# A change to a kernel

A Trainium2 kernel in Tile for eight cores. Each change is traced through the code before it is run; then its result is given, and at the end why.

## The inputs

From the reference program:

~~~python
D_MODEL = 1024
BATCH = 1
SEQ = 512
DEPTH = 2
N_EVEN = (DEPTH + 1) // 2
N_ODD = DEPTH // 2
EPS = 1e-6
S5_WIDTH = D_MODEL // 2
S5_GROUP = 16
S5_GROUPS = S5_WIDTH // S5_GROUP
S5_STATE = 64
DT_MIN = 1e-3
DT_MAX = 1e-1
SWA_HEADS = 8
SWA_HEAD_DIM = 64
SWA_WIDTH = SWA_HEADS * SWA_HEAD_DIM
DILATED_CONFIGS = ((128, 1), (512, 4), (2048, 16))
SWA_BLOCK = 128
ROPE_THETA = 10000.0
EVEN_IN = S5_WIDTH + 3 * SWA_WIDTH
EVEN_MIX = S5_WIDTH + SWA_WIDTH
MLSTM_HEADS = 8
MLSTM_HEAD_DIM = D_MODEL // MLSTM_HEADS
MLSTM_WIDTH = MLSTM_HEADS * MLSTM_HEAD_DIM
MLSTM_CHUNK = 64
CONV_WIDTH = 4
ODD_IN = 4 * MLSTM_WIDTH + 2 * MLSTM_HEADS
MLP_HIDDEN = 4 * D_MODEL
kernel_name = 'hybrid_s5_dilated_swa_mlstm_trunk'
~~~

The reference program's inputs, by name, type and shape, before any split over the cores:

~~~text
x: bfloat16 [1, 512, 1024]
norm_mix_g: bfloat16 [2, 1024]
norm_mlp_g: bfloat16 [2, 1024]
mlp_w1: bfloat16 [2, 1024, 4096]
mlp_w2: bfloat16 [2, 4096, 1024]
ev_w_in: bfloat16 [1, 1024, 2048]
s5_a_re: bfloat16 [1, 32, 64]
s5_a_im: bfloat16 [1, 32, 64]
s5_log_dt: bfloat16 [1, 32]
s5_b_re: bfloat16 [1, 32, 64, 16]
s5_b_im: bfloat16 [1, 32, 64, 16]
s5_c_re: bfloat16 [1, 32, 16, 64]
s5_c_im: bfloat16 [1, 32, 16, 64]
s5_d: bfloat16 [1, 512]
s5_w_glu: bfloat16 [1, 512, 512]
swa_q_g: bfloat16 [1, 64]
swa_k_g: bfloat16 [1, 64]
ev_w_out: bfloat16 [1, 1024, 1024]
od_w_in: bfloat16 [1, 1024, 4112]
od_b_gates: bfloat16 [1, 16]
od_conv_w: bfloat16 [1, 4, 2048]
od_conv_b: bfloat16 [1, 2048]
od_head_g: bfloat16 [1, 1024]
od_w_out: bfloat16 [1, 1024, 1024]
~~~

## The kernel

This version passes the check below. Parts that the changes do not touch are left out, as marked.

~~~python
import math
import numpy as np
import ml_dtypes
import concourse.bass as bass
from concourse import mybir
ALL = ("core_a", "core_b", "hbm")
AF = mybir.ActivationFunctionType
OP = mybir.AluOpType
F32 = mybir.dt.float32
BF = mybir.dt.bfloat16
AX = mybir.AxisListType
# ... lines 12 to 17 stand in the diff
        "mlp_w2": (None, ALL, None),
        "s5_a_re": (None, ALL, None),
        "s5_a_im": (None, ALL, None),
        "s5_log_dt": (None, ALL),
        "s5_b_re": (None, ALL, None, None),
# ... lines 23 to 25 left out
        "s5_d": (None, ALL),
        "s5_w_glu": (None, None, ALL),
        "od_head_g": (None, ALL),
    }
def _tables():
    ident = np.eye(128)
    p = np.arange(128)[:, None]
    j = np.arange(512)[None, :]
    mult = lambda d: ((d >= 0) & (d <= 128)) * 1.0 + ((d >= 0) & (d % 4 == 0)) * 1.0 + ((d >= 0) & (d % 16 == 0)) * 1.0
# ... lines 35 to 43 left out
    blk = (np.arange(128)[:, None] // 64 == np.arange(128)[None, :] // 64) / 64.0
    inv = 10000.0 ** (-np.arange(0, 64, 2) / 64.0)
    ang = inv[np.arange(128) % 32][:, None] * np.arange(512)[None, :]
    tb = np.concatenate([ident, rot, blk], axis=1).astype(ml_dtypes.bfloat16)
    tm = np.concatenate([mb, ctr], axis=1).astype(ml_dtypes.bfloat16)
    um = np.where(f < p, 1e30, 0.0)
    idx = np.concatenate([np.arange(9), 8.0 * np.arange(1, 65)])[None, :] * np.ones((128, 1))
# ... lines 51 to 53 left out
def kernel(tc, ins, outs):
    nc = tc.nc
    out = outs[0]
    V, S, G, T, SY = nc.vector, nc.scalar, nc.gpsimd, nc.tensor, nc.sync
    tbl_b, tbl_m, tbl_i, tbl_f = _tables()
    tb_d = nc.inline_tensor(tbl_b, name="ktb")
# ... lines 60 to 62 left out
    pid = nc.sync.partition_id()
    with tc.sbuf_pool(name="sb", bufs=1) as sb, tc.psum_pool(name="pp", bufs=1) as pp:
        cnt = [0]
        PERS = ("ye", "xn", "xs", "r", "ln", "sq", "xf", "tt", "rl", "h")
        cur = [sb]
        def open_pool(name):
# ... lines 69 to 75 stand in the diff
                return sb.tile(shape, dt, name=f"{nm}{cnt[0]}", tag=nm, bufs=SHARED[nm])
            pool = sb if nm in PERS else cur[0]
            return pool.tile(shape, dt, name=f"{nm}{cnt[0]}")
# ... lines 79 to 128 stand in the diff
        um, idx = idt[:, 0:128], idt[:, 128:201]
        DEP = mybir.DependencyInfo(mybir.DependencyClass.Sync, mybir.DependencyReason.DATA)
        chain = []
        def load(o, i, after=None, depth=3):
            d = SY.dma_start(out=o, in_=i)
            if after is not None:
                tc.add_manual_dep(d.ins, after.ins.name, DEP, reason="phase gate")
            if len(chain) >= depth:
# ... lines 137 to 146 stand in the diff
                load(w1[:, h * 2:(h + 1) * 2], ins["mlp_w1"][l, h * 256:(h + 1) * 256, :].rearrange("(k p) f -> p k f", p=128), after)
            return w1
        def load_w2(l, after):
            w2 = st([128, 4, 1024], BF, "w2_")
# ... lines 151 to 157 stand in the diff
        onesm = sb.tile([128, 128], BF, name="onesm")
        V.memset(onesm[:], 1.0 / 128.0)
        epsb = sb.tile([128, 1], F32, name="epsb")
        V.memset(epsb[:], EPS)
        lneps = sb.tile([128, 1], F32, name="lneps")
        V.memset(lneps[:], math.log(EPS))
        on32 = sb.tile([128, 128], F32, name="on32")
        G.memset(on32[:], 1.0)
        def coll(o, i, **kw):
            with tc.collective(replica_groups=GROUPS, shared_outs=[o], sems=1) as cc:
                (recv,) = cc.sems
                inc = cc.remote_dma_broadcast_einops(o, i, remote_sem=recv, **kw)
                cc.wait_inc(recv, inc, acquire=[o])
        def fold_gain(E, w, gi, a=0, b=8):
            shape = [128, b - a] + list(w.shape[2:])
            g = gbf[:, gi, a:b]
# ... lines 174 to 179 stand in the diff
            p = ps((128, 64))
            for k in range(8):
                T.matmul(p[:], ones[:], sq[:, k, :], start=(k == 0), stop=(k == 7))
            ln = st([128, 64], F32, "ln")
            S.activation(out=ln[:], in_=p[:], func=AF.Ln, scale=1.0 / 1024, bias=epsb[:])
            r = st([128, 64], F32, "r")
            S.activation(out=r[:], in_=ln[:], func=AF.Exp, scale=power)
# ... lines 187 to 209 stand in the diff
            return p.rearrange("p (r f) -> p r f", r=8)
        xbd = st([128, 2, 2, 8, 64], BF, "xbd")
        clb = st([128, 2, 2, 9, 64], BF, "clb")
        G.memset(xbd[:], 0.0)
# ... lines 214 to 259 stand in the diff
        V.tensor_scalar(out=ph[:, 1], in0=ph[:, 0], scalar1=0.25, scalar2=None, op0=OP.add)
        rd = st([128, 2, 2, 73], F32, "rd")
        MAGIC = 12582912.0
# ... lines 263 to 290 stand in the diff
        V.tensor_mul(kr[:], kr[:], k2[:])
        k3, k4 = st([128, 2], F32, "k3"), st([128, 2], F32, "k4")
        V.tensor_mul(k3[:], li, a32[:, 0, :])
        V.tensor_mul(k4[:], lr1[:], a32[:, 1, :])
        V.tensor_sub(ki[:], k3[:], k4[:])
        V.tensor_mul(ki[:], ki[:], k2[:])
        def cmul(E, orr, oi, a_r, a_i, b_r, b_i, shape, neg_im=False):
            t = [st(shape, F32, "cm") for _ in range(4)]
            E.tensor_mul(t[0][:], a_r, b_r)
            E.tensor_mul(t[1][:], a_i, b_i)
            E.tensor_sub(orr, t[0][:], t[1][:])
            E.tensor_mul(t[2][:], a_r, b_i)
            E.tensor_mul(t[3][:], a_i, b_r)
            if neg_im:
                E.tensor_add(t[2][:], t[2][:], t[3][:])
                E.tensor_scalar(out=oi, in0=t[2][:], scalar1=-1.0, scalar2=0.0, op0=OP.mult, op1=OP.add)
            else:
                E.tensor_add(oi, t[2][:], t[3][:])
        bb = st([128, 2, 2, 16], F32, "bb")
        bc2 = lambda a: a.unsqueeze(2).broadcast_to([128, 2, 16])
        b32 = st([128, 2, 2, 16], F32, "b32")
        V.tensor_copy(out=b32[:], in_=braw[:])
        cmul(V, bb[:, 0], bb[:, 1], bc2(kr[:]), bc2(ki[:]), b32[:, 0], b32[:, 1], [128, 2, 16])
# ... lines 314 to 337 stand in the diff
            n = 0
            for i in range(2):
                for j in range(2):
                    n += 1
                    T.matmul(o, xbd[:, i, j, lag, :], clb[:, i, j, 0, :], start=(n == 1), stop=(n == 4 and lag > 0))
            if lag == 0:
# ... lines 344 to 387 stand in the diff
        T.matmul(pm[:], blk64, qsq[:], start=True, stop=True)
        pr = ps()
        T.matmul(pr[:], rotg[:], qk[:], start=True, stop=True)
        lnq = cur[0].tile([128, 512], F32, name="lnq", tag="f2", bufs=2)
        S.activation(out=lnq[:], in_=pm[:], func=AF.Ln, bias=epsb[:])
        rsq = lnq
        S.activation(out=rsq[:], in_=lnq[:], func=AF.Exp, scale=-0.5)
        t1 = st([128, 512], F32, "t1")
        V.tensor_mul(t1[:], qk[:], cosg)
        t2 = cur[0].tile([128, 512], F32, name="t2", tag="f2", bufs=2)
        V.tensor_mul(t2[:], pr[:], sinr)
        V.tensor_add(t1[:], t1[:], t2[:])
        qT = st([64, 512], F32, "qT")
        kT = st([64, 512], F32, "kT")
        V.tensor_mul(qT[:], t1[0:64, :], rsq[0:64, :])
        V.tensor_mul(kT[:], t1[64:128, :], rsq[64:128, :])
        pv = ps((128, 4, 128), BF)
# ... lines 405 to 410 stand in the diff
            for j in range(2):
                for l in range(8):
                    T.matmul(pvs[:, i, j, :], wst[:, i, j, l, :], u3[0:64, :, l], start=(l == 0), stop=(l == 7))
        rc = rotc.unsqueeze(1).broadcast_to([128, 2, 2, 64])
        rsn = rots.unsqueeze(1).broadcast_to([128, 2, 2, 64])
        ma, mb_, vm, zz = (st([128, 2, 2, 64], F32, "s5t") for _ in range(4))
# ... lines 417 to 421 left out
        V.tensor_tensor_scan(out=fl(zz[:]), data0=fl(rho[:]), data1=fl(vm[:]), initial=0.0, op0=OP.mult, op1=OP.add)
# ... lines 423 to 428 left out
        py = ps()
# ... lines 430 to 433 left out
        for l in range(8):
            for i in range(2):
                for j in range(2):
                    n += 1
                    T.matmul(py3[:, 1:64, l], clb[:, i, j, l + 1, :], ss[:, i, j, 0:63], start=False, stop=(n == 32), skip_group_check=True)
        ya = st([64, 512], BF, "ya")
        ge = cur[0].tile([64, 512], F32, name="ge", tag="f2", bufs=2)
        S.activation(out=ge[:], in_=py[0:64, :], func=AF.Square)
        V.tensor_scalar(out=ge[:], in0=ge[:], scalar1=0.044715, scalar2=1.0, op0=OP.mult, op1=OP.add)
        V.tensor_mul(ge[:], ge[:], py[0:64, :])
        V.tensor_scalar(out=ge[:], in0=ge[:], scalar1=-27.0, scalar2=None, op0=OP.max)
        S.activation(out=ge[:], in_=ge[:], func=AF.Exp, scale=-2.0 * math.sqrt(2.0 / math.pi))
        S.activation(out=ge[:], in_=ge[:], func=AF.Ln, bias=1.0)
# ... lines 447 to 453 stand in the diff
            kn = (q + 1) * 128
            psc = ps()
            T.matmul(psc[:, 0:kn], qT[:, q * 128:kn], kT[:, 0:kn], start=True, stop=False)
            T.matmul(psc[:, 0:kn], ident, maskb[:, 384 - 128 * q:512], start=False, stop=True)
            V.tensor_reduce(out=negm[:, q:q + 1], in_=psc[:, 0:kn], axis=AX.X, op=OP.max, negate=True)
            pe = st([128, 4, 128], BF, "pe")
            S.activation(out=pe[:, 0:q + 1, :].rearrange("p a b -> p (a b)"), in_=psc[:, 0:kn], func=AF.Exp, bias=negm[:, q:q + 1])
            ppt = ps((128, 4, 128), BF)
            for k in range(q + 1):
                T.transpose(ppt[:, k, :], pe[:, k, :], ident)
            pT = st([128, 4, 128], BF, "pT")
            V.tensor_mul(pT[:, 0:q + 1, :], ppt[:, 0:q + 1, :], ctr[:, 3 - q:4, :])
            for k in range(q + 1):
                T.matmul(po[:, q * 128:kn], va[:, k, :], pT[:, k, :], start=(k == 0), stop=(k == q))
        ye = st([128, 512], BF, "ye")
        rcd = cur[0].tile([128, 512], F32, name="rcd", tag="f2", bufs=2)
        S.activation(out=rcd[0:64, :], in_=po[0:64, :], func=AF.Ln)
        S.activation(out=rcd[64:128, :], in_=rcd[0:64, :], func=AF.Exp, scale=-1.0)
        V.tensor_mul(ye[64:128, :], po[64:128, :], rcd[64:128, :])
        pz = ps()
# ... lines 474 to 491 stand in the diff
                    d = h * 4 + b
# ... lines 493 to 501 stand in the diff
                    mm = T.matmul(v8(pz[m][:]), w1[:, k, m * 128:(m + 1) * 128], rhs(xa, k), start=(k == 0), stop=False)
                    if k + m == 0 and hook:
                        hook(mm)
            hs = []
            for m in range(4):
                for k in range(4, 8):
                    T.matmul(v8(pz[m][:]), w1[:, k, m * 128:(m + 1) * 128], rhs(xa, k), start=False, stop=(k == 7))
                rl = st([128, 512], F32, "rl")
                S.activation(out=rl[:], in_=pz[m][:], func=AF.Relu)
                h = st([128, 512], BF, "h")
                V.tensor_mul(h[:], pz[m][:], rl[:])
                hs.append(h)
            xn = st([128, 8, 64], F32, "xn")
            xs = [st([128, 4, 64], BF, "xs") for _ in range(2)]
            snds, rcvs = [], []
            for hf in range(2):
                snd = st([128, 8, 4, 64], BF, "snd")
                rcvs.append(st([128, 8, 4, 64], BF, "rcv"))
                for b in range(4):
                    d = hf * 4 + b
                    p = ps()
                    for m in range(4):
                        T.matmul(p[:], w2[:, m, d * 128:(d + 1) * 128], hs[m][:], start=(m == 0), stop=(m == 3))
                    if b % 2 == 0:
                        S.activation(out=snd[:, :, b, :], in_=v8(p[:]), func=AF.Copy)
# ... lines 527 to 551 stand in the diff
        wg = st([128, 8, 2], BF, "wg")
        bg = st([128, 1], BF, "bg")
        def load_odd(mm):
            osrc = ins["od_w_in"][0, :, :].rearrange("(k p) c -> p k c", p=128)
            with nc.allow_non_contiguous_dma(reason="gate columns"):
                for i in range(2):
                    load(wg[:, :, i:i + 1], osrc[:, :, bass.ds(pid + 4096 + 8 * i, 1)], mm)
                    load(bg[i * 64:(i + 1) * 64, 0:1], ins["od_b_gates"][0:1, bass.ds(pid + 8 * i, 1)].broadcast_to([64, 1]))
# ... lines 560 to 566 stand in the diff
        for h in range(4):
            fold_gain(V, owin[:, :, h], 2)
# ... lines 569 to 579 stand in the diff
        def inproj(m, a, b):
            for k in range(a, b):
                mm = T.matmul(v8(pj[m][:]), ws[m][:, k, :], rhs(xa2, k), start=(k == 0), stop=(k == 7))
            return mm
# ... lines 584 to 591 left out
        wout_o = st([128, 8, 1024], BF, "wout")
        load_wout(wout_o, ins["od_w_out"][0, :, :], 1, mo)
        w1_1 = load_w1(1, mo)
        w2_1 = load_w2(1, mo)
# ... lines 596 to 598 left out
        S.activation(out=fa[:], in_=gt[64:128, :], func=AF.Abs, bias=bg32[64:128, :])
        S.activation(out=fa[:], in_=fa[:], func=AF.Exp, scale=-1.0)
        S.activation(out=fa[:], in_=fa[:], func=AF.Ln, bias=1.0)
        fm = st([64, 512], F32, "fm")
        V.tensor_scalar(out=fm[:], in0=gt[64:128, :], scalar1=bg32[64:128, :], scalar2=0.0, op0=OP.add, op1=OP.min)
        Fc = st([64, 512], F32, "Fc")
        V.tensor_tensor_scan(out=Fc[:], data0=fm[:], data1=fa[:], initial=0.0, op0=OP.add, op1=OP.subtract)
        ig = st([64, 512], F32, "ig")
        V.scalar_tensor_tensor(out=ig[:], in0=gt[0:64, :], scalar=bg32[0:64, :], in1=Fc[:], op0=OP.add, op1=OP.subtract)
# ... lines 608 to 611 left out
        V.tensor_scalar(out=acol[:], in0=pac[:], scalar1=-0.5 * math.log(128.0), scalar2=None, op0=OP.add)
        Mx = st([128, 512], F32, "Mx")
        V.tensor_tensor_scan(out=Mx[0:64], data0=ig[:], data1=ig[:], initial=0.0, op0=OP.max, op1=OP.max)
        V.tensor_copy(out=Mx[64:128], in_=Mx[0:64])
        Md = st([128, 4, 128], F32, "Md")
        G.tensor_tensor(out=Md[:], in0=Mx[:].rearrange("p (a b) -> p a b", a=4), in1=um.unsqueeze(1).broadcast_to([128, 4, 128]), op=OP.add)
        fmx = st([64, 512], F32, "fmx")
        G.tensor_tensor(out=fmx[:], in0=Fc[:], in1=Mx[0:64], op=OP.add)
        G.tensor_scalar(out=fmx[:], in0=fmx[:], scalar1=-27.0, scalar2=None, op0=OP.max)
        def decays():
# ... lines 622 to 624 left out
            for s in range(4):
                S.activation(out=Dt[s][:, 0:128], in_=Md[:, s, :], func=AF.Exp, scale=-1.0, bias=acol[:, s:s + 1])
            em = st([128, 512], F32, "em")
            for h in range(2):
                S.activation(out=em[h * 64:(h + 1) * 64], in_=fmx[:], func=AF.Exp, scale=-2.0, bias=lneps[0:64, :])
            return Dt, em
        qkT = []
        for i in range(2):
            qp = st([128, 515], BF, "qp")
            V.memset(qp[:, 0:3], 0.0)
            V.tensor_mul(qp[:, 3:515], pj[1 + i][:], rb2)
            p = ps()
# ... lines 637 to 643 stand in the diff
        pv2 = ps((128, 4, 128), BF)
        for t in range(4):
# ... lines 646 to 652 stand in the diff
        G.tensor_scalar(out=og[:], in0=og[:], scalar1=-43.0, scalar2=None, op0=OP.max)
        S.activation(out=og[:], in_=og[:], func=AF.Exp, scale=-1.0)
        S.activation(out=og[:], in_=og[:], func=AF.Ln, bias=1.0)
        pn, pd = ps(), ps()
        pts = []
        for s in range(4):
            w = 512 - 128 * s
            p = ps()
            T.matmul(p[:, 0:w], qkT[1][:, s * 128:(s + 1) * 128], qkT[0][:, s * 128:512], start=True, stop=True)
# ... lines 662 to 667 left out
        for s in range(4):
            w = 512 - 128 * s
            T.matmul(pd[:, s * 128:512], ones[:], pts[s][:, 0:w], start=(s == 0), stop=(s == 3), skip_group_check=True)
        ddn = st([128, 512], F32, "ddn")
        nsq = st([128, 512], BF, "nsq")
        S.activation(out=nsq[:], in_=pn[:], func=AF.Square)
        pms = ps()
        T.matmul(pms[:], onesm[:], nsq[:], start=True, stop=True)
        S.activation(out=ddn[:], in_=pd[:], func=AF.Square, scale=1e-3)
        V.tensor_max(ddn[:], ddn[:], em[:])
        tot = st([128, 512], F32, "tot")
        V.tensor_add(tot[:], pms[:], ddn[:])
        S.activation(out=tot[:], in_=tot[:], func=AF.Ln)
# ... lines 681 to 709 stand in the diff
~~~

## The check

Each version is built for the chip and then run in the instruction-level simulator with its race detector on. The run must end, and the outputs must be finite and agree with the reference within bounds. A version can fail by a data race, a semaphore race, a deadlock, NaN or inf, wrong values, a read of memory that it has not written, or a refusal by the build. The simulator fills memory that was never written with NaN and refuses most reads of bytes that still belong to an earlier tile. Tile gives a tile its slot at its first write; tiles of one tag take their slots in the order in which the code first writes them, while other ready work may be reordered; a deadlock over slots is found when the kernel is built.

## Change 1, to the kernel above

~~~diff
--- before.py
+++ after.py
@@ -12,6 +12,7 @@
 GROUPS = [list(range(8))]
 EPS = 1e-6
 TWO_PI = 6.283185
+SIN_SET = "silu_and_others"
 def input_shard_spec():
     return {
         "mlp_w1": (None, None, ALL),
@@ -69,7 +70,7 @@
             guard = tc.sbuf_pool(name=name, bufs=1, reuse_waits="tile")
             cur[0] = guard.__enter__()
             return guard
-        SHARED = {"xf": 2, "rcv": 2, "xa": 4, "snd": 2, "rcv": 2, "wout": 2, "rl": 2, "h": 4, "tt": 2, "sq": 1, "ln": 1, "r": 4, "xn": 2, "xs": 4, "cm": 4, "w1_": 1, "w2_": 1}
+        SHARED = {"xf": 2, "yr": 1, "rcv": 2, "xa": 4, "snd": 2, "rcv": 2, "wout": 2, "rl": 2, "h": 4, "tt": 2, "sq": 1, "ln": 1, "r": 4, "xn": 2, "xs": 4, "cm": 4, "w1_": 1, "w2_": 1}
         def st(shape, dt=F32, nm="t"):
             cnt[0] += 1
             if nm in SHARED:
@@ -79,50 +80,49 @@
         def ps(shape=(128, 512), dt=F32, tag="ps", bufs=8):
             cnt[0] += 1
             return pp.tile(list(shape), dt, name=f"ps{cnt[0]}", tag=tag, bufs=bufs)
-        nc.scalar.preload_act_table_set("natural_log_exp_and_others")
         tb = sb.tile([128, tbl_b.shape[1]], BF, name="tb")
-        S.dma_start(out=tb[:], in_=tb_d[:, :])
+        SY.dma_start(out=tb[:], in_=tb_d[:, :])
         ev = open_pool("ev")
         xt = st([128, 4, 1024], BF, "xt")
-        for t in range(4):
-            SY.dma_start(out=xt[:, t, :], in_=ins["x"][0, t * 128:(t + 1) * 128, :])
-        prm = st([49, 128], BF, "prm")
+        for t in range(2):
+            SY.dma_start(out=xt[:, 2 * t:2 * t + 2, :], in_=ins["x"][0, t * 256:(t + 1) * 256, :].rearrange("(t p) d -> p t d", p=128))
+        prm = st([23, 128], BF, "prm")
+        prm2 = st([27, 128], BF, "prm2")
         flat = lambda n: ins[n][:, :, :].flatten()
         rows = lambda a: a.rearrange("(r p) -> r p", p=128)
         S.dma_start(out=prm[0:2, :], in_=rows(flat("s5_a_re")))
         S.dma_start(out=prm[2:4, :], in_=rows(flat("s5_a_im")))
-        S.dma_start(out=prm[4:5, 0:64], in_=ins["swa_q_g"][0:1, :])
-        S.dma_start(out=prm[4:5, 64:128], in_=ins["swa_k_g"][0:1, :])
-        S.dma_start(out=prm[8:24, :], in_=rows(ins["norm_mix_g"][:, :].flatten()))
-        S.dma_start(out=prm[24:40, :], in_=rows(ins["norm_mlp_g"][:, :].flatten()))
-        S.dma_start(out=prm[5:6, :], in_=ins["od_head_g"][0:1, :])
-        S.dma_start(out=prm[6:7, 0:64], in_=ins["s5_d"][0:1, :])
-        S.dma_start(out=prm[6:7, 64:128], in_=ins["s5_d"][0:1, :])
-        for i in range(2):
-            SY.dma_start(out=prm[40 + 4 * i:44 + 4 * i, :], in_=ins["od_conv_w"][0, :, bass.ds(pid * 128 + 1024 * i, 128)])
-            SY.dma_start(out=prm[(7, 48)[i]:(7, 48)[i] + 1, :], in_=ins["od_conv_b"][0:1, bass.ds(pid * 128 + 1024 * i, 128)])
         ldt = st([128, 2], BF, "ldt")
         for g in range(2):
             src = ins["s5_log_dt"][0, :].rearrange("(j g) -> g j", g=2)[g:g + 1, :]
-            S.dma_start(out=ldt[g * 64:(g + 1) * 64, :], in_=src.broadcast_to([64, 2]))
+            G.dma_start(out=ldt[g * 64:(g + 1) * 64, :], in_=src.broadcast_to([64, 2]))
         idt = sb.tile([128, tbl_i.shape[1]], F32, name="idt")
         S.dma_start(out=idt[:], in_=ti_d[:, :])
+        S.dma_start(out=prm[4:20, :], in_=rows(ins["norm_mix_g"][:, :].flatten()))
+        S.dma_start(out=prm[20:21, 0:64], in_=ins["swa_q_g"][0:1, :])
+        S.dma_start(out=prm[20:21, 64:128], in_=ins["swa_k_g"][0:1, :])
         braw = st([128, 2, 2, 16], BF, "braw")
-        craw = st([64, 2, 128], BF, "craw")
+        craw = st([64, 2, 2, 64], BF, "craw")
         for i, n in enumerate(("re", "im")):
             S.dma_start(out=braw[:, i], in_=ins["s5_b_" + n][:, :, :, :].flatten().rearrange("(j p c) -> p j c", p=128, c=16))
-            for h in range(2):
-                S.dma_start(out=craw[:, i, h * 64:(h + 1) * 64], in_=ins["s5_c_" + n][0, :, :, :].rearrange("g c s -> (g c) s"))
+            G.dma_start(out=craw[:, i, 0, :], in_=ins["s5_c_" + n][0, :, :, :].rearrange("g c s -> (g c) s"))
+        for h in range(2):
+            G.dma_start(out=prm[21:22, h * 64:(h + 1) * 64], in_=ins["s5_d"][0:1, :])
         win = st([128, 8, 256], BF, "win")
         wsrc = ins["ev_w_in"][0, :, :].rearrange("(k p) c -> p k c", p=128)
         for i, b0 in ((2, 0), (3, 1536), (0, 512), (1, 1024)):
             SY.dma_start(out=win[:, :, i * 64:(i + 1) * 64], in_=wsrc[:, :, bass.ds(pid * 64 + b0, 64)])
-        xo = st([64, 1024], BF, "xo")
-        SY.dma_start(out=xo[:], in_=ins["x"][0, bass.ds(pid * 64, 64), :])
         tf = st([128, tbl_f.shape[1]], F32, "tf")
         SY.dma_start(out=tf[:], in_=tf_d[:, :])
         tm = st([128, tbl_m.shape[1]], BF, "tm")
         SY.dma_start(out=tm[:], in_=tm_d[:, :])
+        xo = st([64, 1024], BF, "xo")
+        SY.dma_start(out=xo[:], in_=ins["x"][0, bass.ds(pid * 64, 64), :])
+        SY.dma_start(out=prm2[0:16, :], in_=rows(ins["norm_mlp_g"][:, :].flatten()))
+        SY.dma_start(out=prm2[16:17, :], in_=ins["od_head_g"][0:1, :])
+        for i in range(2):
+            SY.dma_start(out=prm2[17 + 5 * i:21 + 5 * i, :], in_=ins["od_conv_w"][0, :, bass.ds(pid * 128 + 1024 * i, 128)])
+            SY.dma_start(out=prm2[21 + 5 * i:22 + 5 * i, :], in_=ins["od_conv_b"][0:1, bass.ds(pid * 128 + 1024 * i, 128)])
         ident, rot0, blk64 = tb[:, 0:128], tb[:, 128:256], tb[:, 256:384]
         maskb, ctr = tm[:, 0:512], tm[:, 512:1024].rearrange("p (m f) -> p m f", m=4)
         cosr, sinr = tf[:, 0:512], tf[:, 512:1024]
@@ -137,10 +137,11 @@
                 tc.add_manual_dep(d.ins, chain[-depth].ins.name, DEP, reason="few loads in flight")
             chain.append(d)
         def load_wout(w, src, halves, after):
-            for r in range(8):
+            n = 128 // halves
+            for r in range(0, 8, halves):
                 for h in range(halves):
-                    n = 128 // halves
-                    load(w[h * n:(h + 1) * n, r, :], src[h * 512 + r * n:h * 512 + (r + 1) * n, :], after)
+                    a = h * 512 + r * n
+                    load(w[h * n:(h + 1) * n, r:r + halves, :], src[a:a + n * halves, :].rearrange("(r p) d -> p r d", p=n), after)
         def load_w1(l, after):
             w1 = st([128, 8, 512], BF, "w1_")
             for h in range(4):
@@ -151,7 +152,8 @@
             for h in range(4):
                 load(w2[:, h], ins["mlp_w2"][l, h * 128:(h + 1) * 128, :], after)
             return w2
-        prT = sb.tile([128, 49], F32, name="prT")
+        prT = sb.tile([128, 23], F32, name="prT")
+        pr2 = sb.tile([128, 27], F32, name="pr2")
         gbf = sb.tile([128, 4, 8], BF, name="gbf")
         ones = sb.tile([128, 128], BF, name="ones")
         V.memset(ones[:], 1.0)
@@ -174,6 +176,12 @@
             for _ in shape[2:]:
                 g = g.unsqueeze(len(g.shape))
             E.tensor_tensor(out=w[:, a:b], in0=w[:, a:b], in1=g.broadcast_to(shape), op=OP.mult)
+        NOSYNC = mybir.DependencyInfo(mybir.DependencyClass.NoSync, mybir.DependencyReason.DATA)
+        def table(after, name="natural_log_exp_and_others"):
+            t = nc.scalar.preload_act_table_set(name)
+            if after is not None:
+                tc.add_manual_dep(t.ins, after.ins.name, NOSYNC, reason="table order")
+            return t
         def rms(xT, power):
             sq = st([128, 8, 64], BF, "sq")
             S.activation(out=sq[:], in_=xT[:], func=AF.Square)
@@ -187,23 +195,12 @@
             return r
         def bcast(cc, sem, o, i, **kw):
             return cc.remote_dma_broadcast_einops(o, i, remote_sem=sem, **kw)
-        def gather_x(xs, r_fn=None):
-            xa = [st([128, 8, 4, 64], BF, "xa") for _ in range(2)]
-            rb = st([128, 8, 64], F32, "rbc") if r_fn else None
-            outs_ = [o[:] for o in xa] + ([rb[:]] if r_fn else [])
-            r = r_fn() if r_fn else None
-            pat = dict(repeat="R p b f -> S p R b f")
-            with tc.collective(replica_groups=GROUPS, shared_outs=outs_, sems=len(outs_)) as cc:
-                s = cc.sems
-                n0 = bcast(cc, s[0], xa[0][:], xs[0][:], **pat)
-                n1 = bcast(cc, s[1], xa[1][:], xs[1][:], **pat)
-                cc.wait_inc(s[0], n0, acquire=[xa[0][:]])
-                if r_fn:
-                    n2 = bcast(cc, s[2], rb[:], r[:], repeat="R p f -> S p R f")
-                cc.wait_inc(s[1], n1, acquire=[xa[1][:]])
-                if r_fn:
-                    cc.wait_inc(s[2], n2, acquire=[rb[:]])
-            return (xa, rb[:].rearrange("p r f -> p (r f)")) if r_fn else xa
+        def xa_pair():
+            return [st([128, 8, 4, 64], BF, "xa") for _ in range(2)]
+        def block(outs_, sems):
+            return tc.collective(replica_groups=GROUPS, shared_outs=outs_, sems=sems)
+        PAT_X = dict(repeat="R p b f -> S p R b f")
+        PAT_Y = dict(rearrange="R p S f -> S p R f")
         def rhs(xa, k):
             return xa[k // 4][:, :, k % 4, :]
         def v8(p):
@@ -214,46 +211,54 @@
         G.memset(clb[:], 0.0)
         va = st([128, 4, 128], BF, "va")
         G.memset(va[:, :, 0:64], 1.0)
-        pprm = ps((128, 49), BF)
-        T.transpose(pprm[:, 0:49], prm[:], ident[0:49, 0:49])
-        V.tensor_copy(out=prT[:], in_=pprm[:, 0:49])
-        V.tensor_copy(out=gbf[:].rearrange("p (l n) k -> p n l k", l=2), in_=prT[:, 8:40].rearrange("p (n l k) -> p n l k", n=2, l=2))
+        dd = st([128, 64], BF, "dd")
+        V.memset(dd[:], 0.0)
         xaT = st([128, 4, 8, 128], BF, "xaT")
         ssq = st([128, 4], F32, "ssq")
-        for t in range(4):
-            pt = ps((128, 8, 128), BF)
+        xpt = {}
+        def x_transpose(t):
+            xpt[t] = ps((128, 8, 128), BF)
             for k in range(8):
-                T.transpose(pt[:, k, :], xt[:, t, k * 128:(k + 1) * 128], ident)
-            V.tensor_copy(out=xaT[:, t], in_=pt[:])
+                T.transpose(xpt[t][:, k, :], xt[:, t, k * 128:(k + 1) * 128], ident)
+        def x_square(t):
             xsq = cur[0].tile([128, 1024], BF, name=f"xsq{t}", tag="xsq", bufs=1)
-            S.activation(out=xsq[:], in_=xt[:, t, :], func=AF.Square, accum_out=ssq[:, t:t + 1])
-        fold_gain(G, win[:, :, 128:256], 0)
-        rt = st([128, 4], F32, "rt")
-        S.activation(out=rt[:], in_=ssq[:], func=AF.Ln, scale=1.0 / 1024, bias=epsb[:])
-        S.activation(out=rt[:], in_=rt[:], func=AF.Exp, scale=-0.5)
-        dr = cur[0].tile([128, 4, 128], F32, name="dr", tag="f2", bufs=2)
-        for t in range(4):
-            V.tensor_scalar(out=dr[:, t, :], in0=ident, scalar1=rt[:, t:t + 1], scalar2=None, op0=OP.mult)
-        prb = ps()
-        T.matmul(prb[:], on32[:], dr[:].rearrange("p t f -> p (t f)"), start=True, stop=True)
-        rb0t = st([128, 512], F32, "rb0t")
-        S.activation(out=rb0t[:], in_=prb[:], func=AF.Copy)
-        rb0 = rb0t[:]
-        g0 = prT[:, 8:16]
-        wlo = st([128, 8, 128], BF, "wlo")
-        whi = st([128, 8, 128], BF, "whi")
-        V.tensor_tensor(out=whi[:], in0=win[:, :, 0:128], in1=gbf[:, 0, :].unsqueeze(2).broadcast_to([128, 8, 128]), op=OP.mult)
-        for k in range(8):
-            V.scalar_tensor_tensor(out=wlo[:, k], in0=win[:, k, 0:128], scalar=g0[:, k:k + 1], in1=whi[:, k], op0=OP.mult, op1=OP.subtract)
+            return S.activation(out=xsq[:], in_=xt[:, t, :], func=AF.Square, accum_out=ssq[:, t:t + 1])
+        def x_evac(t):
+            if t % 2 == 0:
+                V.tensor_copy(out=xaT[:, t], in_=xpt[t][:])
+            else:
+                S.activation(out=xaT[:, t], in_=xpt[t][:], func=AF.Copy)
+        manual = tc.manual_schedule(engines={mybir.EngineType.PE, mybir.EngineType.Activation, mybir.EngineType.DVE})
+        manual.__enter__()
+        table(None)
+        x_transpose(0)
+        x_evac(0)
+        x_square(0)
+        x_transpose(1)
+        x_evac(1)
+        pprm = ps((128, 64), BF)
+        T.transpose(pprm[:, 0:22], prm[0:22, :], ident[0:22, 0:22])
+        V.tensor_copy(out=prT[:, 0:22], in_=pprm[:, 0:22])
+        V.tensor_copy(out=gbf[:].rearrange("p (l n) k -> p n l k", l=2)[:, 0], in_=prT[:, 4:20].rearrange("p (l k) -> p l k", l=2))
         a32 = st([128, 3, 2], F32, "a32")
         V.tensor_copy(out=a32[:, 0:2, :], in_=prT[:, 0:4].rearrange("p (a j) -> p a j", a=2))
         V.tensor_copy(out=a32[:, 2, :], in_=ldt[:])
         dt = st([128, 2], F32, "dt")
         S.activation(out=dt[:], in_=a32[:, 2, :], func=AF.Exp)
+        k0, k1, k2, kr, ki = (st([128, 2], F32, "kk") for _ in range(5))
+        V.tensor_mul(k0[:], a32[:, 0, :], a32[:, 0, :])
+        V.tensor_mul(k1[:], a32[:, 1, :], a32[:, 1, :])
+        V.tensor_add(k0[:], k0[:], k1[:])
+        V.reciprocal(out=k2[:], in_=k0[:])
         ar = st([128, 2], F32, "ar")
         V.tensor_mul(ar[:], a32[:, 0, :], dt[:])
         th = st([128, 2], F32, "th")
         V.scalar_tensor_tensor(out=th[:], in0=a32[:, 1, :], scalar=1.0 / (2 * math.pi), in1=dt[:], op0=OP.mult, op1=OP.mult)
+        ex = st([128, 2, 9], F32, "ex")
+        for j in range(2):
+            S.activation(out=ex[:, j, :], in_=idx[:, 0:9], func=AF.Exp, scale=ar[:, j:j + 1])
+        table(None, SIN_SET)
+        x_square(1)
         ph = st([128, 2, 2, 73], F32, "ph")
         for j in range(2):
             V.tensor_scalar(out=ph[:, 0, j, :], in0=idx, scalar1=th[:, j:j + 1], scalar2=None, op0=OP.mult)
@@ -263,28 +268,26 @@
         V.tensor_scalar(out=rd[:], in0=ph[:], scalar1=MAGIC, scalar2=None, op0=OP.add)
         V.tensor_scalar(out=rd[:], in0=rd[:], scalar1=MAGIC, scalar2=None, op0=OP.subtract)
         V.tensor_sub(ph[:], ph[:], rd[:])
-        ex = st([128, 2, 9], F32, "ex")
-        for j in range(2):
-            S.activation(out=ex[:, j, :], in_=idx[:, 0:9], func=AF.Exp, scale=ar[:, j:j + 1])
         sc = st([128, 2, 2, 73], F32, "sc")
         S.activation(out=sc[:], in_=ph[:], func=AF.Sin, scale=TWO_PI)
-        nc.scalar.preload_act_table_set("natural_log_exp_and_others")
+        x_transpose(2)
+        x_evac(2)
+        x_transpose(3)
+        x_evac(3)
+        x_square(2)
+        x_square(3)
+        table(None)
+        rt = st([128, 4], F32, "rt")
+        S.activation(out=rt[:], in_=ssq[:], func=AF.Ln, scale=1.0 / 1024, bias=epsb[:])
+        S.activation(out=rt[:], in_=rt[:], func=AF.Exp, scale=-0.5)
         lp = st([128, 2, 2, 9], F32, "lp")
         V.tensor_mul(lp[:, 0], ex[:], sc[:, 1, :, 0:9])
         V.tensor_mul(lp[:, 1], ex[:], sc[:, 0, :, 0:9])
         rho = st([128, 2, 2, 64], F32, "rho")
-        for i in range(2):
-            V.tensor_copy(out=rho[:, i], in_=ex[:, :, 8:9].broadcast_to([128, 2, 64]))
-        V.memset(rho[:, :, :, 0:1], 0.0)
         rotc, rots = sc[:, 1, :, 9:73], sc[:, 0, :, 9:73]
         lr1 = st([128, 2], F32, "lr1")
         V.tensor_scalar(out=lr1[:], in0=lp[:, 0, :, 1], scalar1=-1.0, scalar2=None, op0=OP.add)
         li = lp[:, 1, :, 1]
-        k0, k1, k2, kr, ki = (st([128, 2], F32, "kk") for _ in range(5))
-        V.tensor_mul(k0[:], a32[:, 0, :], a32[:, 0, :])
-        V.tensor_mul(k1[:], a32[:, 1, :], a32[:, 1, :])
-        V.tensor_add(k0[:], k0[:], k1[:])
-        V.reciprocal(out=k2[:], in_=k0[:])
         V.tensor_mul(k0[:], lr1[:], a32[:, 0, :])
         V.tensor_mul(k1[:], li, a32[:, 1, :])
         V.tensor_add(kr[:], k0[:], k1[:])
@@ -314,24 +317,69 @@
         xc = st([128, 2, 2, 8, 16], BF, "xc")
         lpb = lambda i, a, b: lp[:, i, :, a:b].unsqueeze(3).broadcast_to([128, 2, b - a, 16])
         bbb = lambda i, n: i.unsqueeze(2).broadcast_to([128, 2, n, 16])
-        cmul(G, xc[:, 0], xc[:, 1], lpb(0, 0, 8), lpb(1, 0, 8), bbb(bb[:, 0], 8), bbb(bb[:, 1], 8), [128, 2, 8, 16])
+        cmul(V, xc[:, 0], xc[:, 1], lpb(0, 0, 8), lpb(1, 0, 8), bbb(bb[:, 0], 8), bbb(bb[:, 1], 8), [128, 2, 8, 16])
+        for g in range(2):
+            h = slice(g * 64, (g + 1) * 64)
+            for j in range(2):
+                c0 = (2 * j + g) * 16
+                V.tensor_copy(out=xbd[h, :, j, :, c0:c0 + 16], in_=xc[h, :, j])
+        fold_gain(G, win[:, :, 128:256], 0)
+        whi = st([128, 8, 128], BF, "whi")
+        V.tensor_tensor(out=whi[:], in0=win[:, :, 0:128], in1=gbf[:, 0, :].unsqueeze(2).broadcast_to([128, 8, 128]), op=OP.mult)
+        wlo = st([128, 8, 128], BF, "wlo")
+        for k in range(8):
+            V.scalar_tensor_tensor(out=wlo[:, k], in0=win[:, k, 0:128], scalar=prT[:, 4 + k:5 + k], in1=whi[:, k], op0=OP.mult, op1=OP.subtract)
+        dr = cur[0].tile([128, 4, 128], F32, name="dr", tag="f2", bufs=2)
+        G.tensor_tensor(out=dr[:], in0=ident.unsqueeze(1).broadcast_to([128, 4, 128]), in1=rt[:].unsqueeze(2).broadcast_to([128, 4, 128]), op=OP.mult)
+        wst = st([64, 2, 2, 8, 128], BF, "wst")
+        pws = {}
+        def w_transpose(i, j):
+            pws[i, j] = ps((64, 8, 128), BF)
+            for l in range(8):
+                T.transpose(pws[i, j][:, l, :], xbd[:, i, j, 7 - l, :], ident)
+        pq, pu = ps(), ps()
+        v4 = lambda p: p.rearrange("p (t f) -> p t f", t=4)
+        for k in range(8):
+            m0 = T.matmul(v4(pu[:]), win[:, k, 128:256], xaT[:, :, k, :], start=(k == 0), stop=(k == 7))
+        prb = ps()
+        T.matmul(prb[:], on32[:], dr[:].rearrange("p t f -> p (t f)"), start=True, stop=True)
+        rb0t = st([128, 512], F32, "rb0t")
+        S.activation(out=rb0t[:], in_=prb[:], func=AF.Copy)
+        rb0 = rb0t[:]
+        w_transpose(0, 0)
+        w_transpose(1, 0)
+        S.activation(out=wst[:, 0, 0], in_=pws[0, 0][:], func=AF.Copy)
+        uv = st([128, 512], BF, "uv")
+        V.tensor_mul(uv[:], pu[:], rb0)
+        for k in range(8):
+            T.matmul(v4(pq[:]), whi[:, k, :], xaT[:, :, k, :], start=(k == 0), stop=False)
+            T.matmul(v4(pq[:]), wlo[:, k, :], xaT[:, :, k, :], start=False, stop=(k == 7))
+        w_transpose(0, 1)
+        w_transpose(1, 1)
+        V.tensor_copy(out=wst[:, 1, 0], in_=pws[1, 0][:])
+        S.activation(out=wst[:, 0, 1], in_=pws[0, 1][:], func=AF.Copy)
+        qk = st([128, 512], F32, "qk")
+        V.tensor_mul(qk[:], pq[:], rb0)
+        V.tensor_copy(out=wst[:, 1, 1], in_=pws[1, 1][:])
+        for i in range(2):
+            V.tensor_copy(out=rho[:, i], in_=ex[:, :, 8:9].broadcast_to([128, 2, 64]))
+        V.memset(rho[:, :, :, 0:1], 0.0)
+        manual.__exit__(None, None, None)
+        G.tensor_copy(out=craw[:, :, 1, :], in_=craw[:, :, 0, :])
         pc = ps((128, 2, 64), BF)
         for i in range(2):
-            T.transpose(pc[:, i, :], craw[:, i, :], ident[0:64, 0:64])
+            T.transpose(pc[:, i, :], craw[:, i].rearrange("p a b -> p (a b)"), ident[0:64, 0:64])
         cc32 = st([128, 2, 2, 16], F32, "cc32")
         for g in range(2):
             V.tensor_copy(out=cc32[g * 64:(g + 1) * 64], in_=pc[g * 64:(g + 1) * 64].rearrange("p i (j g c) -> p i j g c", j=2, g=2)[:, :, :, g, :])
         clc = st([128, 2, 2, 9, 16], BF, "clc")
-        cmul(V, clc[:, 0], clc[:, 1], lpb(0, 0, 9), lpb(1, 0, 9), bbb(cc32[:, 0], 9), bbb(cc32[:, 1], 9), [128, 2, 9, 16], neg_im=True)
+        cmul(G, clc[:, 0], clc[:, 1], lpb(0, 0, 9), lpb(1, 0, 9), bbb(cc32[:, 0], 9), bbb(cc32[:, 1], 9), [128, 2, 9, 16], neg_im=True)
         for g in range(2):
             h = slice(g * 64, (g + 1) * 64)
             for j in range(2):
                 c0 = (2 * j + g) * 16
-                G.tensor_copy(out=xbd[h, :, j, :, c0:c0 + 16], in_=xc[h, :, j])
-                V.tensor_copy(out=clb[h, :, j, :, c0:c0 + 16], in_=clc[h, :, j])
-        dd = st([128, 64], BF, "dd")
-        V.memset(dd[:], 0.0)
-        V.tensor_scalar(out=dd[0:64, :], in0=ident[0:64, 0:64], scalar1=prT[0:64, 6:7], scalar2=None, op0=OP.mult)
+                G.tensor_copy(out=clb[h, :, j, :, c0:c0 + 16], in_=clc[h, :, j])
+        V.tensor_scalar(out=dd[0:64, :], in0=ident[0:64, 0:64], scalar1=prT[0:64, 21:22], scalar2=None, op0=OP.mult)
         pk = ps()
         for lag in range(8):
             o = pk[0:64, lag * 64:(lag + 1) * 64]
@@ -344,44 +392,13 @@
                 T.matmul(o, dd[:], ident[:, 0:64], start=False, stop=True)
         kall = st([64, 8, 64], BF, "kall")
         S.activation(out=kall[:], in_=pk[0:64].rearrange("p (l c) -> p l c", l=8), func=AF.Copy)
-        wst = st([64, 2, 2, 8, 128], BF, "wst")
-        for i in range(2):
-            for j in range(2):
-                pw = ps((64, 8, 128), BF)
-                for l in range(8):
-                    T.transpose(pw[:, l, :], xbd[:, i, j, 7 - l, :], ident)
-                if j == 0:
-                    S.activation(out=wst[:, i, j], in_=pw[:], func=AF.Copy)
-                else:
-                    V.tensor_copy(out=wst[:, i, j], in_=pw[:])
         g32 = st([128, 1], F32, "g32")
-        V.tensor_copy(out=g32[64:128, :], in_=prT[64:128, 4:5])
-        V.tensor_scalar(out=g32[0:64, :], in0=prT[0:64, 4:5], scalar1=0.125, scalar2=None, op0=OP.mult)
+        V.tensor_copy(out=g32[64:128, :], in_=prT[64:128, 20:21])
+        V.tensor_scalar(out=g32[0:64, :], in0=prT[0:64, 20:21], scalar1=0.125, scalar2=None, op0=OP.mult)
         cosg = cosr
         V.tensor_scalar(out=cosg, in0=cosr, scalar1=g32[:], scalar2=None, op0=OP.mult)
         rotg = st([128, 128], F32, "rotg")
         V.tensor_scalar(out=rotg[:], in0=rot0, scalar1=g32[:], scalar2=None, op0=OP.mult)
-        pq, pu = ps(), ps()
-        v4 = lambda p: p.rearrange("p (t f) -> p t f", t=4)
-        for k in range(8):
-            m0 = T.matmul(v4(pu[:]), win[:, k, 128:256], xaT[:, :, k, :], start=(k == 0), stop=(k == 7))
-        uv = st([128, 512], BF, "uv")
-        V.tensor_mul(uv[:], pu[:], rb0)
-        for k in range(8):
-            T.matmul(v4(pq[:]), whi[:, k, :], xaT[:, :, k, :], start=(k == 0), stop=False)
-            T.matmul(v4(pq[:]), wlo[:, k, :], xaT[:, :, k, :], start=False, stop=(k == 7))
-        qk = st([128, 512], F32, "qk")
-        V.tensor_mul(qk[:], pq[:], rb0)
-        x0T = sb.tile([128, 8, 64], F32, name="x0T")
-        pt0 = ps((128, 8, 64), BF)
-        for k in range(8):
-            T.transpose(pt0[:, k, :], xo[:, k * 128:(k + 1) * 128], ident[0:64, 0:64])
-        V.tensor_copy(out=x0T[:], in_=pt0[:])
-        wglu = sb.tile([64, 8, 64], BF, name="wglu")
-        load(wglu[:], ins["s5_w_glu"][0, :, :].rearrange("(r p) c -> p r c", p=64), m0)
-        wout_e = st([128, 8, 1024], BF, "wout")
-        load_wout(wout_e, ins["ev_w_out"][0, :, :], 2, m0)
-        w1_0 = load_w1(0, m0)
         qsq = st([128, 512], BF, "qsq")
         S.activation(out=qsq[:], in_=qk[:], func=AF.Square)
         pm = ps()
@@ -405,6 +422,20 @@
         for t in range(4):
             T.transpose(pv[:, t, :], uv[:, t * 128:(t + 1) * 128], ident)
         S.activation(out=va[:, :, 64:128], in_=pv[:, :, 64:128], func=AF.Copy)
+        x0T = sb.tile([128, 8, 64], F32, name="x0T")
+        pt0 = ps((128, 8, 64), BF)
+        for k in range(8):
+            T.transpose(pt0[:, k, :], xo[:, k * 128:(k + 1) * 128], ident[0:64, 0:64])
+        V.tensor_copy(out=x0T[:], in_=pt0[:])
+        pprm2 = ps((128, 64), BF)
+        T.transpose(pprm2[:, 0:27], prm2[:], ident[0:27, 0:27])
+        V.tensor_copy(out=pr2[:], in_=pprm2[:, 0:27])
+        V.tensor_copy(out=gbf[:].rearrange("p (l n) k -> p n l k", l=2)[:, 1], in_=pr2[:, 0:16].rearrange("p (l k) -> p l k", l=2))
+        wglu = sb.tile([64, 8, 64], BF, name="wglu")
+        load(wglu[:], ins["s5_w_glu"][0, :, :].rearrange("(r p) c -> p r c", p=64), m0)
+        wout_e = st([128, 8, 1024], BF, "wout")
+        load_wout(wout_e, ins["ev_w_out"][0, :, :], 2, m0)
+        w1_0 = load_w1(0, m0)
         u3 = uv[:].rearrange("p (c l) -> p c l", l=8)
         pvs = ps((128, 2, 2, 64))
         for i in range(2):
@@ -447,7 +478,12 @@
         S.activation(out=ge[:], in_=ge[:], func=AF.Exp, scale=-1.0)
         V.tensor_mul(ya[:], ge[:], py[0:64, :])
         yall = st([64, 8, 512], BF, "w2_")
-        coll(yall[:], ya[:], repeat="R p f -> S p R f")
+        yr = st([128, 8, 64], BF, "yr")
+        xa1 = xa_pair()
+        blk_a = block([yall[:], yr[:], xa1[0][:], xa1[1][:]], 4)
+        cc = blk_a.__enter__()
+        n = bcast(cc, cc.sems[0], yall[:], ya[:], repeat="R p f -> S p R f")
+        cc.wait_inc(cc.sems[0], n, acquire=[yall[:]])
         po = ps()
         negm = st([128, 4], F32, "negm")
         for q in range(4):
@@ -474,18 +510,19 @@
         for r in range(8):
             mg = T.matmul(pz[0:64, :], wglu[:, r, :], yall[:, r, :], start=(r == 0), stop=(r == 7))
         tz = st([64, 512], BF, "tz")
-        S.activation(out=tz[:], in_=pz[0:64, :], func=AF.Tanh, scale=0.5)
+        tz_i = S.activation(out=tz[:], in_=pz[0:64, :], func=AF.Tanh, scale=0.5)
         V.tensor_scalar(out=tz[:], in0=tz[:], scalar1=0.5, scalar2=0.5, op0=OP.mult, op1=OP.add)
         V.tensor_mul(ye[0:64, :], tz[:], ya[:])
-        nc.scalar.preload_act_table_set("natural_log_exp_and_others")
+        table(tz_i)
         fold_gain(V, w1_0, 1, 0, 4)
         fold_gain(V, w1_0, 1, 4, 8)
         w2_0 = load_w2(0, mg)
-        def out_proj(y, w, xT):
-            yr = st([128, 8, 64], BF, "yr")
-            coll(yr[:], y[:].rearrange("p (s f) -> p s f", s=8), rearrange="R p S f -> S p R f")
+        def out_proj(cc, sems, y, yr, w, xT, xa):
+            n = bcast(cc, sems[0], yr[:], y[:].rearrange("p (s f) -> p s f", s=8), **PAT_Y)
+            cc.wait_inc(sems[0], n, acquire=[yr[:]])
             xn = st([128, 8, 64], F32, "xn")
             xs = [st([128, 4, 64], BF, "xs") for _ in range(2)]
+            inc = []
             for h in range(2):
                 p = ps((128, 4, 64))
                 for b in range(4):
@@ -493,9 +530,12 @@
                     for r in range(8):
                         T.matmul(p[:, b, :], w[:, r, d * 128:(d + 1) * 128], yr[:, r, :], start=(r == 0), stop=(r == 7))
                 V.tensor_add(xs[h][:], p[:], xT[:, h * 4:(h + 1) * 4, :])
+                inc.append(bcast(cc, sems[1 + h], xa[h][:], xs[h][:], **PAT_X))
                 V.tensor_add(xn[:, h * 4:(h + 1) * 4, :], p[:], xT[:, h * 4:(h + 1) * 4, :])
-            return xn, xs
-        def mlp(xa, w1, w2, r2, xT, last, hook=None):
+            for h in range(2):
+                cc.wait_inc(sems[1 + h], inc[h], acquire=[xa[h][:]])
+            return xn
+        def mlp(xa, w1, w2, r2, xT, shared, after_half, last, hook=None):
             pz = [ps() for _ in range(4)]
             for k in range(4):
                 for m in range(4):
@@ -527,25 +567,26 @@
                     else:
                         V.tensor_copy(out=snd[:, :, b, :], in_=v8(p[:]))
                 snds.append(snd)
-            with tc.collective(replica_groups=GROUPS, shared_outs=[o[:] for o in rcvs], sems=2) as cc:
-                inc = [bcast(cc, cc.sems[h], rcvs[h][:], snds[h][:], rearrange="R p S b f -> S p R b f") for h in range(2)]
-                for h in range(2):
-                    cc.wait_inc(cc.sems[h], inc[h], acquire=[rcvs[h][:]])
+            blk = block([o[:] for o in rcvs] + shared, 2 + len(shared))
+            cc = blk.__enter__()
+            inc = [bcast(cc, cc.sems[h], rcvs[h][:], snds[h][:], rearrange="R p S b f -> S p R b f") for h in range(2)]
             for hf in range(2):
                 rcv = rcvs[hf]
+                cc.wait_inc(cc.sems[hf], inc[hf], acquire=[rcv[:]])
                 p = ps((128, 4, 64))
                 for r in range(8):
                     T.matmul(p[:], ident, rcv[:, r], start=(r == 0), stop=(r == 7))
                 t = st([128, 4, 64], F32, "tt")
                 V.tensor_mul(t[:], p[:], r2[:].unsqueeze(1).broadcast_to([128, 4, 64]))
                 V.tensor_add(xs[hf][:], t[:], xT[:, hf * 4:(hf + 1) * 4, :])
+                after_half(cc, hf, xs[hf])
                 if not last:
                     V.tensor_add(xn[:, hf * 4:(hf + 1) * 4, :], t[:], xT[:, hf * 4:(hf + 1) * 4, :])
-            return xn, xs
+            return xn, blk, cc
+        x1T = out_proj(cc, cc.sems[1:4], ye, yr, wout_e, x0T, xa1)
+        blk_a.__exit__(None, None, None)
         ev.__exit__(None, None, None)
         cur[0] = sb
-        x1T, xs1 = out_proj(ye, wout_e, x0T)
-        xa1 = gather_x(xs1)
         r1 = rms(x1T, -1.0)
         od = open_pool("od")
         owin = st([128, 8, 4, 128], BF, "owin")
@@ -560,7 +601,19 @@
             for i in range(4):
                 for h in range(2):
                     load(owin[:, h * 4:(h + 1) * 4, i, :], osrc[:, h * 4:(h + 1) * 4, bass.ds(pid * 128 + i * 1024, 128)])
-        x2T, xs2 = mlp(xa1, w1_0, w2_0, r1, x1T, False, load_odd)
+        xa2 = xa_pair()
+        rbc = st([128, 8, 64], F32, "rbc")
+        inc2 = []
+        def send_x2(cc, h, xs):
+            inc2.append(bcast(cc, cc.sems[2 + h], xa2[h][:], xs[:], **PAT_X))
+        x2T, blk_b, cc = mlp(xa1, w1_0, w2_0, r1, x1T, [xa2[0][:], xa2[1][:], rbc[:]], send_x2, False, load_odd)
+        cc.wait_inc(cc.sems[2], inc2[0], acquire=[xa2[0][:]])
+        r2 = rms(x2T, -0.5)
+        inc2.append(bcast(cc, cc.sems[4], rbc[:], r2[:], repeat="R p f -> S p R f"))
+        cc.wait_inc(cc.sems[3], inc2[1], acquire=[xa2[1][:]])
+        cc.wait_inc(cc.sems[4], inc2[2], acquire=[rbc[:]])
+        blk_b.__exit__(None, None, None)
+        rb2 = rbc[:].rearrange("p r f -> p (r f)")
         wgr = st([128, 8, 2, 64], BF, "wgr")
         fold_gain(V, wg, 2)
         V.tensor_copy(out=wgr[:], in_=wg[:].unsqueeze(3).broadcast_to([128, 8, 2, 64]))
@@ -569,11 +622,10 @@
         cdg = st([128, 2, 4, 128], BF, "cdg")
         for i in range(2):
             for j in range(4):
-                V.tensor_scalar(out=cdg[:, i, j, :], in0=ident, scalar1=prT[:, 40 + 4 * i + j:41 + 4 * i + j], scalar2=None, op0=OP.mult)
-        cb = [prT[:, 7:8], prT[:, 48:49]]
+                V.tensor_scalar(out=cdg[:, i, j, :], in0=ident, scalar1=pr2[:, 17 + 5 * i + j:18 + 5 * i + j], scalar2=None, op0=OP.mult)
+        cb = [pr2[:, 21:22], pr2[:, 26:27]]
         bg32 = st([128, 1], F32, "bg32")
         V.tensor_copy(out=bg32[:], in_=bg[:, 0:1])
-        xa2, rb2 = gather_x(xs2, lambda: rms(x2T, -0.5))
         wg2 = wgr[:].rearrange("p k i c -> p k (i c)")
         ws = [wg2, owin[:, :, 0], owin[:, :, 1], owin[:, :, 2], owin[:, :, 3]]
         pj = [ps() for _ in range(5)]
@@ -637,7 +689,7 @@
             for j in range(4):
                 T.matmul(p[:], cdg[:, i, j, :], qp[:, j:j + 512], start=(j == 0), stop=(j == 3))
             o = st([128, 512], BF, "qko")
-            S.activation(out=o[:], in_=p[:], func=AF.Silu, bias=cb[i])
+            silu = S.activation(out=o[:], in_=p[:], func=AF.Silu, bias=cb[i])
             qkT.append(o)
         vt = st([128, 512], BF, "vt")
         V.tensor_mul(vt[:], pj[3][:], rb2)
@@ -646,7 +698,7 @@
             T.transpose(pv2[:, t, :], vt[:, t * 128:(t + 1) * 128], ident)
         v2 = st([128, 4, 128], BF, "v2")
         V.tensor_copy(out=v2[:], in_=pv2[:])
-        nc.scalar.preload_act_table_set("natural_log_exp_and_others")
+        table(silu)
         Dt, em = decays()
         og = st([128, 512], F32, "og")
         V.tensor_mul(og[:], pj[4][:], rb2)
@@ -681,29 +733,28 @@
         V.scalar_tensor_tensor(out=tot[:], in0=tot[:], scalar=0.5, in1=og[:], op0=OP.mult, op1=OP.add)
         S.activation(out=tot[:], in_=tot[:], func=AF.Exp, scale=-1.0)
         y2 = st([128, 512], BF, "ye")
-        V.scalar_tensor_tensor(out=y2[:], in0=pn[:], scalar=prT[:, 5:6], in1=tot[:], op0=OP.mult, op1=OP.mult)
+        V.scalar_tensor_tensor(out=y2[:], in0=pn[:], scalar=pr2[:, 16:17], in1=tot[:], op0=OP.mult, op1=OP.mult)
         od.__exit__(None, None, None)
         cur[0] = sb
         fold_gain(V, w1_1, 3, 0, 4)
         fold_gain(V, w1_1, 3, 4, 8)
-        x3T, xs3 = out_proj(y2, wout_o, x2T)
-        xa3 = gather_x(xs3)
+        yr2 = st([128, 8, 64], BF, "yr")
+        xa3 = xa_pair()
+        with block([yr2[:], xa3[0][:], xa3[1][:]], 3) as cc:
+            x3T = out_proj(cc, cc.sems, y2, yr2, wout_o, x2T, xa3)
         r3 = rms(x3T, -1.0)
-        _, xs4 = mlp(xa3, w1_1, w2_1, r3, x3T, True)
-        xfs = []
         xg = st([64, 2, 8, 512], BF, "wout")
-        xgs = [xg[:, h] for h in range(2)]
-        for h in range(2):
+        inc4 = []
+        def send_out(cc, h, xs):
             pf = ps((64, 4, 128), BF)
             for k in range(4):
-                T.transpose(pf[:, k, :], xs4[h][:, k, :], ident)
+                T.transpose(pf[:, k, :], xs[:, k, :], ident)
             xf = st([64, 512], BF, "xf")
             V.tensor_copy(out=xf[:], in_=pf[:].rearrange("p a b -> p (a b)"))
-            xfs.append(xf)
-        with tc.collective(replica_groups=GROUPS, shared_outs=[xg[:]], sems=2) as cc:
-            inc = [bcast(cc, cc.sems[h], xgs[h], xfs[h][:], repeat="R p f -> S p R f") for h in range(2)]
-            for h in range(2):
-                cc.wait_inc(cc.sems[h], inc[h], acquire=[xgs[h]])
+            inc4.append(bcast(cc, cc.sems[2 + h], xg[:, h], xf[:], repeat="R p f -> S p R f"))
+        _, blk_d, cc = mlp(xa3, w1_1, w2_1, r3, x3T, [xg[:, 0], xg[:, 1]], send_out, True)
         for h in range(2):
-            eng = (SY, S)[h]
-            eng.dma_start(out=out[0, :, h * 512:(h + 1) * 512].rearrange("(r f) d -> f r d", f=64), in_=xgs[h])
+            cc.wait_inc(cc.sems[2 + h], inc4[h], acquire=[xg[:, h]])
+        blk_d.__exit__(None, None, None)
+        for h in range(2):
+            (SY, S)[h].dma_start(out=out[0, :, h * 512:(h + 1) * 512].rearrange("(r f) d -> f r d", f=64), in_=xg[:, h])
~~~

### Trace

1. Hunks in order:
 - `SIN_SET` is a new table-set name. `SHARED` gains `"yr": 1`.
 - Input DMAs: `x` comes in two transfers, `prm` splits into `prm` (23 rows) and `prm2` (27 rows), `craw` becomes [64,2,2,64], and several queues change.
 - `load_wout` moves `halves` row blocks per DMA. `prT` splits into `prT` and `pr2`.
 - `table()` adds a NoSync edge. `gather_x` gives way to `xa_pair`, `block`, `PAT_X` and `PAT_Y`.
 - The head is rewritten inside `manual_schedule` for PE, Activation and DVE. Some work moves between V and G.
 - `x0T`, `pr2` and the first weight loads move later.
 - Four longer collective blocks: `blk_a` (4 semaphores), `blk_b` (5), an unnamed one (3), `blk_d` (4).
 - `out_proj` takes `cc`, and `mlp` takes `shared` and `after_half`. `send_x2` and `send_out` run inside `mlp`.

2. Does every parameter row have a writer and the right reader?
 - `prm`: rows 0-3 hold `a_re` and `a_im`, 4-19 the mix gains, 20 the q/k gains, 21 `s5_d` in two halves. The transpose takes `prm[0:22, :]`, so unwritten row 22 is never read.
 - `prT[:, 4 + k]` is layer 0's mix gain, `prT[..., 20:21]` feeds `g32`, and `21:22` feeds `dd`. All match.
 - `prm2`: 0-15 MLP gains, 16 head gain, 17-20 and 22-25 convolution taps, 21 and 26 biases: 27 rows in all. Readers `17 + 5 * i + j`, `pr2[:, 21:22]`, `pr2[:, 26:27]` and `pr2[:, 16:17]` agree.
 - The 27-column bf16 transpose has an odd count. The Trainium skill's PSUM page says this zeroes the half-word after the last element. That is column 27 of a 64-column tile, and only `0:27` is read.

3. `gbf` is written in two parts. The view `"p (l n) k -> p n l k"` at n=0 fills entries 0 and 2 from `prT[:, 4:20]`, and n=1 fills 1 and 3 from `pr2[:, 0:16]`. `fold_gain` uses 0 on `win`, 1 on `w1_0`, 2 on `owin` and `wg`, 3 on `w1_1`. The n=1 write precedes `fold_gain(V, w1_0, 1, 0, 4)` in the code.

4. Layouts.
 - `x`: t=0 fills slots 0 and 1 from rows 0-255, with `(t p) d` giving row t·128+p; t=1 fills slots 2 and 3.
 - `load_wout` with halves=2: n=64, r=0,2,4,6. At r=2, h=1, a=512+128=640; its 128 rows split into slots 2 and 3 on partitions 64-127. The old form put 640 into slot 2 and 704 into slot 3. With halves=1, r runs 0..7 with a=128r, as before.
 - `craw`: the copy reads `craw[:, :, 0, :]` and writes `craw[:, :, 1, :]`, disjoint, before the flattened [64,128] transpose.

5. Can the fixed engine order in the manual region deadlock over PSUM? First writes under tag `ps` (8 slots): xpt0, xpt1, pprm, xpt2, xpt3, pu, prb, pws00, pws10, pq, pws01, pws11. `pu` is written before `pq` although created after it, harmless since the slot comes at first write. The ninth, pws10, needs a free slot, such as xpt0's, freed by DVE's first `x_evac(0)`. `pq` can take xpt1's, freed by ACT before `dt`. pws01 can take pprm's, freed by the `prT` copy; pws11 can take xpt2's, freed by `x_evac(2)`. Every evacuation precedes, on its engine, anything that needs the later PE work.

6. Cross-engine cycles there? ACT: square 0, evac 1, `dt`, `ex`, square 1, `sc`, evac 3, squares 2 and 3, `rt`. `dt` waits on DVE's `a32`; `ph` waits on `dt`; `sc` waits on `ph`; `lp` waits on `sc`, and `x_evac(2)` sits between without needing `sc`. On G, `fold_gain` needs `gbf` and `win`, and `dr` needs `rt`; neither needs the `pu` matmul that consumes the fold. PE then reaches `prb`, and ACT makes `rb0t` before copying `wst`. DVE's `uv` waits on that, and `qk` on `pq`. The graph runs forward only.

7. Tags in the head: `cm` has 4 buffers. The two V calls reuse slots in order. The later G call waits for V's last reads, which do not need G's `clc`. `xbd` is memset on G and diagonally filled by V before `w_transpose`. `kk` and `s5t` are not shared tags.

8. Operands: V's `cmul` has its SBUF inputs all starting at partition 0, so the quadrant hang condition does not arise. `uv` and `qk` each take one PSUM input. G's new work (`dr`, `clc`, `clb` copies, `craw`) touches SBUF only, as the PSUM page requires of GpSimd.

9. Table sets: does `silu_and_others` hold Sin? The Trainium skill does not list it. Its ScalarE page says a compiler pass loads the right set before any activation needing one, and that copy-like functions sit in every set. A wrong guess should cost a load; an unknown name would be refused, and the lines cannot show that.

10. `blk_a`: `yall` (tag `w2_`, 1 slot) is received, waited on with acquire, then read up to `mg`. `load_w2(0, mg)` comes inside the block and needs that slot. If release came only at block exit, the load would just move later, since `out_proj` does not use `w2_0`. `yr` and `xa1` are first occupants of their slots. `ev` exits after `out_proj`, but `xn`, `xs`, `yr` and `xa` are shared tags in `sb`, so none lands in `ev`.

11. `blk_b`: outs rcv0, rcv1, xa2[0], xa2[1], rbc with sems 0..4; `send_x2` uses `cc.sems[2 + h]`. Order: wait 0, sum half 0, send on 2, wait 1, sum half 1, send on 3, wait 2, `rms`, send `rbc` on 4, wait 3, wait 4. Each semaphore has one broadcast and one wait, and every send a core awaits depends only on earlier waits. x2T's second half is written before `rms`.

12. Later blocks: `xa3` takes xa1's slots after the first `mlp`, and `yr2` takes `yr`'s after `out_proj`. `xs` cycles 4 slots, two per stage. Both are listed in `shared_outs`, so the block covers the reuse. In `blk_d`, `xg` takes `wout_e`'s slot, long read. `send_out` uses sems 2 and 3, both awaited before the output DMAs. The listed outs `xg[:, 0]` and `xg[:, 1]` are disjoint.

13. Names and space: `silu` and `tz_i` exist before `table` uses them, and the removed `xs1`, `xs2`, `rb2` uses are all replaced. SBUF growth is a few hundred bytes for `prm2`, against one `yr` copy saved.

14. Nothing printed yields a fault. The riskiest access is peers' remote writes into `xa2` and `xa3` inside long blocks, closed by `cc.wait_inc(..., acquire=[xa[h][:]])` and the outs declared at `block`. Residual doubt lies in how the builder treats compute inside a collective and in the set name. The forecast is a pass.

Verdict before the run: it passes the check (chance of passing: 68 in 100).

### Result

The version passed the check.

## Why change 1 passed

A near version produced NaN or inf:

~~~text
concourse.bass_interp.WorkerFailure: Worker process crashed during simulation: 1 (exit code 1), 2 (exit code 1), 4 (exit code 1), 5 (exit code 1), 6 (exit code 1), 7 (exit code 1), 8 (exit code 1)
Worker 1 raised bass_rust.NonfiniteError: ps19_194 has 64 nan elements, 2.272727272727273%
(The other workers' errors are in this exception's `raised`, and on stderr.)
~~~

From that version to this one:

~~~diff
--- before.py
+++ after.py
@@ -107,5 +107,6 @@
             S.dma_start(out=braw[:, i], in_=ins["s5_b_" + n][:, :, :, :].flatten().rearrange("(j p c) -> p j c", p=128, c=16))
             G.dma_start(out=craw[:, i, 0, :], in_=ins["s5_c_" + n][0, :, :, :].rearrange("g c s -> (g c) s"))
-        G.dma_start(out=prm[21:22, 0:64], in_=ins["s5_d"][0:1, :])
+        for h in range(2):
+            G.dma_start(out=prm[21:22, h * 64:(h + 1) * 64], in_=ins["s5_d"][0:1, :])
         win = st([128, 8, 256], BF, "win")
         wsrc = ins["ev_w_in"][0, :, :].rearrange("(k p) c -> p k c", p=128)
~~~

The most delicate spot is the repacked parameter tile. Row 21 of `prm` holds `s5_d`, which has 64 values, while `T.transpose(pprm[:, 0:22], prm[0:22, :], ident[0:22, 0:22])` reads all 128 columns of 22 rows. The passing version fills both halves with `for h in range(2)` around `G.dma_start(out=prm[21:22, h * 64:(h + 1) * 64], ...)`.

The near version wrote only columns 0 to 63. Its message reports 64 NaN elements, 2.2727 %, in `ps19_194`; 64 / 0.022727 is 2816, which is 128 x 22, the size of that transpose's output. Counting the `st` and `ps` calls in code order, `pprm` is the nineteenth, which fits the name `ps19`. The 64 NaN are column 21 on partitions 64 to 127, where the transpose puts the unwritten columns 64 to 127 of row 21. The message gives a PSUM tile and a count, not the source line.

Past the copy into `prT`, those values have no use: `dd` reads only `prT[0:64, 21:22]`. The ground comes from the check: the simulator fills unwritten memory with NaN, and here the NaN that the copy into `prT` reads fails. A transpose of the whole row whose result is copied out whole therefore needs the whole row written, even where the copied values have no use. Row 22 is unwritten too, but the transpose stops at row 21. Row 20 is filled by the separate `swa_q_g` and `swa_k_g` loads. What the near version would do on a chip was not run.

The trace in hindsight. The forecast was right. Step 2 decided it: it asked for a writer of every `prm` row and recorded "21 `s5_d` in two halves", and the second half is exactly the write the near version lacks. Its 22 rows and 27 columns recount correctly. Step 14 named the peers' writes into `xa2` and `xa3` as riskiest; the near run shows an easier break in row 21. It rightly named both `cc.wait_inc` and the outs declared at `block`: here `cc.wait_inc` holds no engine and orders this core's later accesses to the acquired buffers, so protecting earlier contents rests on `block` and unprinted builder behaviour. Steps 9, 10 and 12 rested partly on such assumptions. The pass settles, for build and simulator only, that the set name is accepted and that these longer blocks finish without a reported race.

To carry over. When small parameters are repacked into the rows of one tile that a single transpose reads, check that every column of every row read has a writer, including halves whose transposed values nobody uses.
